# A change to a kernel

A Trainium2 kernel in raw Bass. Each change is traced through the code before it is run; then its result is given, and at the end why.

## The inputs

From the reference program:

~~~python
D_MODEL = 2048
BATCH = 1
SEQ = 512
DEPTH = 1
DEC_BATCH = 8
DEC_SEQ = 1
PAST_LEN = 4096
PAGE_SIZE = 128
A_HEADS = 8
A_KV_HEADS = 2
A_HEAD_DIM = 128
A_WIDTH = A_HEADS * A_HEAD_DIM
IDX_HEADS = 16
IDX_DIM = 64
TOPK_MAX = 256
Q_BLOCK = 128
B_HEADS = 8
B_KDIM = 128
B_VDIM = 128
B_WIDTH = B_HEADS * B_VDIM
CONV_W = 4
CONV_DIM = 2 * B_HEADS * B_KDIM + B_WIDTH
GDN_CHUNK = 64
NORM_EPS = 1e-6
_SPLIT_SIZES = (A_WIDTH, A_KV_HEADS * A_HEAD_DIM, A_KV_HEADS * A_HEAD_DIM, IDX_HEADS * IDX_DIM, IDX_DIM, IDX_HEADS, A_WIDTH,
                CONV_DIM, B_HEADS, B_HEADS, B_WIDTH, D_MODEL, D_MODEL)
N_IN = sum(_SPLIT_SIZES)
kernel_name = 'dsa_gdn_parallel_hybrid_step'
_drawn_inputs = setup_inputs
def setup_inputs(seed: int = 0) -> dict:
    key = jax.random.key(seed)
    ks = jax.random.split(key, 24)
    f32 = jnp.float32
    n_pages = PAST_LEN // PAGE_SIZE
    n_used = DEC_BATCH * n_pages
    n_pool = n_used + max(1, n_used // 4)
    def nrm(k, shape, s=1.0):
        return jax.random.normal(k, shape, f32) * s
    x_prompt = nrm(ks[0], (BATCH, SEQ, D_MODEL))
    x_sample = nrm(ks[1], (DEC_BATCH, DEC_SEQ, D_MODEL))
    cache_k = nrm(ks[2], (DEPTH, n_pool, PAGE_SIZE, A_KV_HEADS, A_HEAD_DIM))
    cache_v = nrm(ks[3], (DEPTH, n_pool, PAGE_SIZE, A_KV_HEADS, A_HEAD_DIM))
    cache_kidx = nrm(ks[4], (DEPTH, n_pool, PAGE_SIZE, IDX_DIM))
    state_conv = nrm(ks[5], (DEPTH, DEC_BATCH, CONV_W - 1, CONV_DIM))
    state_ssm = nrm(ks[6], (DEPTH, DEC_BATCH, B_HEADS, B_KDIM, B_VDIM), 0.05)
    page_table = jax.random.permutation(ks[7], n_pool)[:n_used].reshape(DEC_BATCH, n_pages).astype(jnp.int32)
    pre_norm = 1.0 + nrm(ks[8], (DEPTH, D_MODEL), 0.02)
    post_norm = 1.0 + nrm(ks[9], (DEPTH, D_MODEL), 0.02)
    w_in = nrm(ks[10], (DEPTH, D_MODEL, N_IN), D_MODEL ** -0.5)
    idx_k_norm = 1.0 + nrm(ks[11], (DEPTH, IDX_DIM), 0.02)
    conv_w = nrm(ks[12], (DEPTH, CONV_W, CONV_DIM), CONV_W ** -0.5)
    a_log = jnp.log(jax.random.uniform(ks[13], (DEPTH, B_HEADS), f32, 1.0, 16.0))
    dt = jnp.exp(jax.random.uniform(ks[14], (DEPTH, B_HEADS), f32, math.log(1e-3), math.log(1e-1)))
    dt_bias = dt + jnp.log(-jnp.expm1(-dt))
    gdn_norm = 1.0 + nrm(ks[15], (DEPTH, B_VDIM), 0.02)
    w_pa = nrm(ks[16], (DEPTH, A_WIDTH, D_MODEL), A_WIDTH ** -0.5)
    w_pb = nrm(ks[17], (DEPTH, B_WIDTH, D_MODEL), B_WIDTH ** -0.5)
    w_o = nrm(ks[18], (DEPTH, D_MODEL, D_MODEL), D_MODEL ** -0.5)
    return {'x_prompt': x_prompt, 'x_sample': x_sample, 'cache_k': cache_k, 'cache_v': cache_v,
            'cache_kidx': cache_kidx, 'state_conv': state_conv, 'state_ssm': state_ssm, 'page_table': page_table,
            'pre_norm': pre_norm, 'post_norm': post_norm, 'w_in': w_in, 'idx_k_norm': idx_k_norm, 'conv_w': conv_w,
            'a_log': a_log, 'dt_bias': dt_bias, 'gdn_norm': gdn_norm, 'w_pa': w_pa, 'w_pb': w_pb, 'w_o': w_o}
def setup_inputs(seed=0):
    import zlib
    import numpy as np
    out = dict(_drawn_inputs(seed))
    spreads = {}
    factors = {}
    for name, (base, spread) in spreads.items():
        noise = np.random.default_rng([zlib.crc32(name.encode()), seed]).standard_normal(out[name].shape)
        drawn = base * np.exp(spread * noise) if base else spread * noise
        out[name] = __import__('jax').numpy.asarray(drawn.astype(out[name].dtype))
    for name, factor in factors.items():
        out[name] = (out[name] * factor).astype(out[name].dtype)
    return out
~~~

## The kernel

This version passes the check below. Parts that the changes do not touch are left out, as marked.

~~~python
from contextlib import ExitStack
import concourse.bass as bass
from concourse import mybir
ALU = mybir.AluOpType
ACT = mybir.ActivationFunctionType
F32 = mybir.dt.float32
BF16 = mybir.dt.bfloat16
F16 = mybir.dt.float16
I32 = mybir.dt.int32
U32 = mybir.dt.uint32
AX = mybir.AxisListType.X
P = 128
D = 2048
KT = D // P
NP = 512
NS = 8
T = NP + NS
HALF = T // 2
TT = NP // P
TOK = [P] * TT + [NS]
HD = 128
AH, AKV = 8, 2
GRP = AH // AKV
# ... lines 24 to 33 left out
TAKEN = -3.0e38
# ... lines 35 to 43 left out
U_K, U_V, U_QI = 8, 10, 12
U_BQ, U_BK, U_BV = 8, 16, 24
G_B, G_H, G_C, G_A, G_D, G_G, G_Z, G_E, G_F = 0, 20, 28, 60, 68, 72, 88, 92, 124
L_F = 108
W_SC = 256.0
X_SC = 16.0
UNSC = 1.0 / (W_SC * X_SC)
def tok(t):
    return slice(t * P, t * P + TOK[t])
def build(nc, x_prompt, x_sample, cache_k, cache_v, cache_kidx, state_conv, state_ssm, page_table, pre_norm,
          post_norm, w_in, idx_k_norm, conv_w, a_log, dt_bias, gdn_norm, w_pa, w_pb, w_o,
          y_p, y_s, k_p, v_p, kidx_p, conv_p, ssm_p, k_s, v_s, kidx_s, conv_s, ssm_s):
    with ExitStack() as ctx:
        def sb(name, shape, dt=F32):
            return ctx.enter_context(nc.sbuf_tensor(name, shape, dt))
        def sem(name):
            return ctx.enter_context(nc.semaphore(name))
        hT = sb("hT", [P, KT, 2, T], F16)
        raw = sb("raw", [P, 2, KT, P])
        wsp = sb("wsp", [P, 2, 2, KT, P], F16)
        UA = sb("UA", [P, 20, T])
        UB = sb("UB", [P, 32, T])
        idx = sb("idx", [P, TT, NP])
        UAf = UA[:, :, :].rearrange("p a b -> p (a b)")
        UBf = UB[:, :, :].rearrange("p a b -> p (a b)")
        idf = idx[:, :, :].rearrange("p a b -> p (a b)")
        hTf = hT[:, :, :, :].rearrange("p a s b -> p (a s b)").bitcast(F32)
        UA16 = UAf[:, 0:8 * T].bitcast(F16).rearrange("p (k s n) -> p k s n", k=8, s=2)
        UBq16 = UBf[:, U_BQ * T:(U_BQ + 8) * T].bitcast(F16).rearrange("p (k s n) -> p k s n", k=8, s=2)
        mT16 = UBf[:, 16 * T:32 * T].bitcast(F16).rearrange("p (k s n) -> p k s n", k=16, s=2)
# ... lines 74 to 78 left out
        parT = sb("parT", [P, 113])
        stT = sb("stT", [P, 24, 24])
# ... lines 81 to 83 left out
        kIT = sb("kIT", [P, T])
# ... lines 85 to 99 left out
        qm = sb("qm", [P, 1088])
# ... lines 101 to 103 left out
        top8 = sb("top8", [P, TT, 8])
# ... lines 105 to 117 left out
        g_pre = parT[:, 0:16]
        gdn_g = parT[:, 112:113]
        def conv_col(j, tile):
            return parT[:, 16 + 24 * j + tile:17 + 24 * j + tile]
# ... lines 122 to 135 left out
        QS = UAf[:, U_QI * T:U_QI * T + 8 * T]
# ... lines 137 to 144 left out
        QS = UAf[:, U_QI * T:U_QI * T + 8 * T]
        Lb = QS[:, 0:1024].rearrange("p (r n) -> p r n", r=2)
        PTs = QS[:, 1024:2048].rearrange("p (r n) -> p r n", r=2)
        KTs = QS[:, 2048:2562].rearrange("p (n c) -> p n c", n=2)
        kv_sel = QS[:, 2562:2562 + 1536].rearrange("p (s h c) -> p s h c", s=3, h=2)
        Ls = idf[0:64, 0:257]
        PTs_s = idf[:, 512:640].rearrange("p (h c) -> p h c", h=2)
        tmpS = idf[:, 640:704]
        kd = idf[:, 0:512].rearrange("p (c n) -> p c n", c=4)
        vb = idf[:, 512:1024].rearrange("p (c n) -> p c n", c=4)
        Ds = idf[:, 1024:1536].rearrange("p (c n) -> p c n", c=4)
        atT = idf[:, 1536:2048].rearrange("p (c n) -> p c n", c=4)
        R2 = UAf[:, U_K * T:U_K * T + 4 * T]
        Mb = [R2[:, 512 * i:512 * i + 512].rearrange("p (c n) -> p c n", c=4) for i in range(4)]
        Yt = qm[:, 0:512].rearrange("p (c n) -> p c n", c=4)
        outn = qm[:, 512:1024].rearrange("p (c n) -> p c n", c=4)
# ... lines 161 to 165 left out
        nrm = [idf[:, 0:T], idf[:, T:2 * T], idf[:, 2 * T:3 * T], qm[:, 0:T]]
        cvt = kIT[:, :]
        gate = [kIT[:, :], stT[:, :, :].rearrange("p a b -> p (a b)")[:, 0:T]]
        win = gsm[:, :, :].rearrange("p a b -> p (a b)")[:, 0:264].rearrange("p (c t) -> p c t", c=24)
        gate_e = [UBf[:, 0:T], UBf[:, T:2 * T]]
        gate_m = [idf[:, 0:T], idf[:, T:2 * T]]
        gate_d = nc.dram_tensor("gates", (2, KT, P, T), F32).ap()
        Sld = [idf[:, 512 * i:512 * i + 512].rearrange("p (r n) -> p r n", r=4) for i in range(4)]
# ... lines 174 to 180 stand in the diff
        Yo = UAf[:, 0:5 * D].rearrange("p (t d) -> p t d", t=5)
        xf = UBf[:, 0:4 * D].rearrange("p (t d) -> p t d", t=4)
        xfs = hTf[:, 0:D]
        postb = hTf[:, D:2 * D]
        osq = hTf[:, 2 * D:3 * D]
        pj = [ctx.enter_context(nc.psum_tensor(f"pj{i}", [P, 2, 512], F32)) for i in range(2)]
# ... lines 187 to 192 left out
        w_hi, w_lo, x_tmp, x_hi = sem("w_hi"), sem("w_lo"), sem("x_tmp"), sem("x_hi")
# ... lines 194 to 197 left out
        proj_done, proj_evac, y_evac = sem("proj_done"), sem("proj_evac"), sem("y_evac")
# ... lines 199 to 203 left out
        cnt_part, cnt_all, srch, topk = sem("cnt_part"), sem("cnt_all"), sem("srch"), sem("topk")
# ... lines 205 to 212 left out
        cv_ps, cv_sb, cv_out, cv_acc, cv_silu, cv_step = (sem(n) for n in (
            "cv_ps", "cv_sb", "cv_out", "cv_acc", "cv_silu", "cv_step"))
        nq_sq, nq_ps, nq_rt, nq_done = sem("nq_sq"), sem("nq_ps"), sem("nq_rt"), sem("nq_done")
# ... lines 216 to 225 left out
        waited = sem("waited")
# ... lines 227 to 229 left out
        mrg, g_nt_in = sem("mrg"), sem("g_nt_in")
        z_silu, gated = sem("z_silu"), sem("gated")
# ... lines 232 to 236 left out
            def link(ins):
                n[0] += 1
                ins.then_inc(s, 1)
                eng.wait_ge(s, n[0])
# ... lines 241 to 251 left out
        def zb_group(z):
            return G_D + z if z < 4 else G_Z + z - 4
# ... lines 254 to 257 left out
        def _(sp):
# ... lines 259 to 267 left out
            sp.dma_start(conv_s[0, :, 0:2, :], state_conv[0, :, 1:3, :]).then_inc(cv_out, 16)
            def load(slot, src, dst=None):
                sp.dma_start(raw[:, slot, :, :] if dst is None else dst, src).then_inc(w_in_s[slot], 16)
            def split_free(v):
                sp.wait_ge(w_lo, v)
                sp.sem_inc(waited, 1)
            def in_loads(i, base, col, first=0):
                for u in range(first, 4):
                    split_free(4 * i + (base + u - 1))
                    load(u % 2, w_in_v[:, :, bass.ds(col + P * u + 4 * P * i, P)])
# ... lines 278 to 280 left out
            with sp.Fori(1, 5) as i:
                in_loads(i, 0, C_Q)
            with sp.Fori(0, 2) as i:
                in_loads(i, G_H, C_GB)
            with sp.Fori(0, 8) as i:
                in_loads(i, G_C, C_ZA)
            with sp.Fori(0, 2) as i:
                in_loads(i, G_A, C_GB + 8 * P)
            in_loads(0, G_D, C_ZB)
            with sp.Fori(0, 4) as i:
                in_loads(i, G_G, C_GA)
            in_loads(0, G_Z, C_ZB + 4 * P)
            def merge_load(i, j):
                col = 4 * P * i + P * j
                split_free(4 * i + (G_E + j - 1))
                load(j % 2, pa_v[:, :, bass.ds(col, P)], raw[:, j % 2, 0:8, :])
                load(j % 2, pb_v[:, :, bass.ds(col, P)], raw[:, j % 2, 8:16, :])
            def gates_back(i, j, used):
                if used is not None:
                    sp.wait_ge(y_evac, used)
                    sp.sem_inc(waited, 1)
                n = 4 * i + j
                for br, dst in ((0, gate[j % 2]), (1, gate_m[j % 2])):
                    sp.dma_start(dst.unsqueeze(1), gate_d[br, bass.ds(n, 1)].rearrange("n p t -> p n t")).then_inc(gate_in[j % 2], 16)
# ... lines 305 to 308 left out
            sp.wait_ge(gated, 16)
# ... lines 310 to 314 left out
            with sp.Fori(1, 4) as i:
# ... lines 316 to 318 left out
            with sp.Fori(0, 4) as i:
# ... lines 320 to 322 left out
            sp.wait_ge(y_evac, 32)
# ... lines 324 to 334 left out
        def _(pool):
# ... lines 336 to 366 left out
            g.memset(qm[:, :], 0.0).then_inc(consts, 1)
            g.memset(ab[:, :, :], 0.0).then_inc(consts, 1)
            g.memset(small[:, 0:20], 1.0).then_inc(consts, 1)
            g.memset(Y[:, :, NPG:NPG + 1], TAKEN).then_inc(consts, 1)
# ... lines 371 to 407 left out
            for n in range(AH * TT):
                L = P * (n % TT + 1)
# ... lines 410 to 430 left out
        def _(pe):
# ... lines 432 to 466 left out
            def project_step(pair, slot, rhs, k, k0=0, kn=KT):
                for ws, xs in ((0, 0), (0, 1), (1, 0)):
                    for half in range(2):
                        m = te.matmul(pj[pair][:, half, 0:HALF], wsp[:, slot, ws, k0 + k, :],
                                      rhs[:, k, xs, half * HALF:half * HALF + HALF],
                                      start=(k == 0 and ws + xs == 0), stop=(k == kn - 1 and ws == 1))
                if k == kn - 1:
                    m.then_inc(proj_done, 1)
            def project(pair, slot, rhs, k0=0, kn=KT):
                for k in range(kn):
                    project_step(pair, slot, rhs, k, k0, kn)
            def parts(group_of):
                step = [0]
                def part(n):
                    for x in range(n):
                        f, k = divmod(step[0], KT)
                        step[0] += 1
                        if k == 0:
                            pe.wait_ge(w_lo, group_of(f) + 1)
                            pe.wait_ge(proj_evac, group_of(f))
# ... lines 487 to 489 left out
            zb_part = parts(zb_group)
            def tiles_b(i, first):
                for u in range(4):
                    pe.wait_ge(w_lo, 4 * i + (u + 1))
                    if not (first and u < 2):
                        pe.wait_ge(proj_evac, 4 * i + (u - 1))
                    project(u % 2, u % 2, hT)
            tiles_b(0, True)
            with pe.Fori(1, 5) as i:
                tiles_b(i, False)
            pe.wait_ge(proj_evac, 20)
            pe.wait_ge(kiT_sb, 2)
            for t in range(5):
# ... lines 503 to 505 left out
                for c in range(4):
                    m = te.transpose(mb[t % 2][0:n, c * P:c * P + P], UA[:, U_K + c, tok(t)], ident[:, :])
                m.then_inc(kv_ps, 1)
            te.matmul(mb[2][:, 0:64], swap[:, :], UA[:, U_QI:U_QI + 8, NP:T], start=True, stop=True).then_inc(q_swap, 1)
# ... lines 510 to 513 left out
            for n in range(48):
# ... lines 515 to 517 left out
                lo = 64 * (hh % 2)
                te.matmul(mb[n % 4][:, 0:P * (t + 1)], UA[lo:lo + 64, U_QI + hh // 2, tok(t)],
                          kIT[lo:lo + 64, 0:P * (t + 1)], start=True, stop=True).then_inc(idx_ps, 1)
# ... lines 521 to 531 left out
            def kidx_score(b):
# ... lines 533 to 535 left out
                for c in range(16):
                    m = te.matmul(pj[0][:, b % 2, 32 * c:32 * c + 32], kTp[b % 2][:, c, :], qblk[:, b, :],
# ... lines 538 to 545 left out
            pe.wait_ge(proj_evac, G_C)
            for b in range(NS):
                m = te.matmul(pj[1][:, 0, 16 * b:16 * b + 16], kIT[0:64, NP + b:NP + b + 1].broadcast_to([64, P]),
# ... lines 549 to 555 left out
            with pe.Fori(0, 8) as i:
                for u in range(4):
                    pe.wait_ge(w_lo, 4 * i + (G_C + u + 1))
                    pe.wait_ge(proj_evac, 4 * i + (G_C + u - 1))
                    project(u % 2, u % 2, hT)
# ... lines 561 to 589 left out
            pe.wait_ge(proj_evac, G_A)
            def logits(n):
# ... lines 592 to 594 left out
                te.matmul(mb[n % 2][:, 0:P * (t + 1)], UA[:, h, tok(t)], UA[:, U_K + h // GRP, 0:P * (t + 1)],
# ... lines 596 to 603 left out
            def probs_v(n):
# ... lines 605 to 608 left out
                c0 = (h // GRP) * HD
                for l in range(t + 1):
                    m = te.matmul(pj[0][:, n % 2, 0:P], vn[:, l, c0:c0 + HD], PTs[:, n % 2, l * P:l * P + P],
# ... lines 612 to 627 left out
            pe.wait_ge(proj_evac, G_D)
            for b in range(NS):
                pe.wait_ge(kv_in[b % 3], 32 * (b // 3 + 1))
                if b >= 2:
                    pe.wait_ge(sk_sb, b - 1)
                for n in range(AKV):
                    for half in range(2):
# ... lines 635 to 643 stand in the diff
            te.transpose(mb[2][:, 0:64], Ls[:, 0:P], ident[0:64, 0:64])
            te.transpose(mb[2][:, 64:128], Ls[:, P:2 * P], ident[0:64, 0:64])
            te.matmul(mb[2][:, 128:192], Ls[:, 256:257].broadcast_to([64, P]), ident[0:64, 0:64],
# ... lines 647 to 664 left out
            def head_sums(n):
# ... lines 666 to 668 left out
                for half in range(2):
                    m = te.matmul(pj[0][:, half, 0:HALF], ones[:, :], nrm[n % 4][:, half * HALF:half * HALF + HALF],
                                  start=True, stop=True)
# ... lines 672 to 678 stand in the diff
            te.matmul(mb[2][:, 32:64], ones[:, :], gv[:, 0, 0:32], start=True, stop=True).then_inc(dec_ps, 1)
            pe.wait_ge(dec_v, 2)
            for h in range(BH):
# ... lines 682 to 685 left out
                for c in range(TT):
                    te.transpose(mb[0][:, c * P:c * P + P], UB[:, U_BK + h, tok(c)], ident[:, :])
                    te.transpose(mb[1][:, c * P:c * P + P], UB[:, U_BV + h, tok(c)], ident[:, :])
                    te.matmul(mb[3][:, c * P:c * P + P], UB[:, U_BK + h, tok(c)], UB[:, U_BK + h, tok(c)],
                              start=True, stop=True)
                    m = te.matmul(pj[0][:, 0, c * P:c * P + P], UB[:, U_BQ + h, tok(c)], UB[:, U_BK + h, tok(c)],
# ... lines 692 to 700 left out
                for c in range(TT):
                    m = te.transpose(pj[0][:, 1, c * P:c * P + P], outn[:, c, :], ident[:, :])
# ... lines 703 to 726 left out
                for c in range(TT):
                    e = TT * h + c
                    if c:
                        pe.wait_ge(c_s, e)
                        te.matmul(mb[0][:, c * P:c * P + P], UB[:, U_BK + h, tok(c)], Sst, start=True, stop=True).then_inc(c_ks, 1)
# ... lines 732 to 740 left out
                    if c:
                        m = te.matmul(pj[0][:, 0, c * P:c * P + P], UB[:, U_BQ + h, tok(c)], Sst, start=True, stop=True)
# ... lines 743 to 754 left out
            zb_part(8)
            for q in range(16):
# ... lines 757 to 761 left out
                zb_part(1)
# ... lines 763 to 765 left out
            zb_part(8)
            pe.wait_ge(s_tsb, 2)
            for q in range(16):
                pe.wait_ge(s_vx, q + 1)
                if q >= 2:
                    pe.wait_ge(s_new, q - 1)
                te.matmul(mb[2 + q % 2][:, :], kns, vexp[q % 2].rearrange("p r n -> p (r n)"),
                          start=True, stop=True).then_inc(s_op, 1)
# ... lines 774 to 793 stand in the diff
            pe.wait_ge(y_evac, 32)
            def out_T(i, j, first):
                pe.wait_ge(proj_evac, 4 * i + (93 + j))
                if not (first and j < 2):
# ... lines 798 to 800 left out
                te.transpose(mb[2 + j % 2][0:NS, 0:P], oT[j % 2][:, NP:T], ident[:, :]).then_inc(oT_ps, 1)
            def out_tiles(i, first):
                for u in range(4):
                    pe.wait_ge(w_lo, 4 * i + (L_F + u + 1))
                    if not (first and u < 2):
                        pe.wait_ge(proj_evac, 4 * i + (92 + u - 1))
                    project(u % 2, u % 2, mT16)
                    if not (first and u == 0):
                        if u:
                            out_T(i, u - 1, first)
# ... lines 811 to 813 left out
            with pe.Fori(1, 4) as i:
# ... lines 815 to 817 left out
        def _(act):
# ... lines 819 to 833 left out
            def hi(slot, arrived, freed, i=None):
                act.wait_ge(w_in_s[slot], arrived)
                if freed is not None:
# ... lines 837 to 852 left out
            sc.activation(kIT[:, 0:NP], mb[1][:, :], ACT.Copy).then_inc(kiT_sb, 1)
            sc.activation(kIT[:, NP:T], mb[2][:, 0:NS], ACT.Copy).then_inc(kiT_sb, 1)
            def evac(dst, pair, done, func=ACT.Copy):
                act.wait_ge(proj_done, done)
                sc.activation(dst.rearrange("p (h n) -> p h n", h=2), pj[pair][:, :, 0:HALF], func, scale=UNSC).then_inc(proj_evac, 1)
            def gate_out_tile(f, place, before=2):
                x = f - before
# ... lines 860 to 864 left out
                act.wait_ge(proj_evac, done)
                act.dma_start(gate_d[1 - f // 16, f % 16], place).then_inc(gate_out[f % 2], 16)
            def zb_out(z):
                done = zb_group(z) + 1
                evac(UA[:, U_QI + z, :], 1, done)
                hi(z % 2, 16 * ((done + 1) // 2 + 1) + (16 if z >= 6 else 0), done)
            def evac_in(U, i, g0, u0):
                for u in range(4):
                    evac(U[:, bass.ds(4 * i + (u0 + u), 1), :].rearrange("p a b -> p (a b)"), u % 2, 4 * i + (g0 + u + 1))
                    hi(u % 2, 32 * i + 16 * ((g0 + u + 2) // 2 + 1), 4 * i + (g0 + u + 1))
            with act.Fori(0, 5) as i:
                evac_in(UA, i, G_B, 0)
# ... lines 877 to 894 left out
            for n in range(48):
                L = P * (n // 16 + 2)
# ... lines 897 to 899 left out
                sc.activation(rel[:, n % 4, 0:L], mb[n % 4][:, 0:L], ACT.Relu).then_inc(idx_relu, 1)
# ... lines 901 to 913 left out
            with act.Fori(0, 2) as i:
                evac_in(UB, i, G_C, 0)
            with act.Fori(2, 8) as i:
                for u in range(4):
                    done = 4 * i + (G_C + u + 1)
                    act.wait_ge(proj_done, done)
                    act.sem_inc(waited, 1)
                    sc.activation(win[:, bass.ds(4 * i + (u - 8), 1), :].rearrange("p a b -> p (a b)"),
                                  pj[u % 2][:, 1, HALF - 11:HALF], ACT.Copy, scale=UNSC)
                    tile = UB[:, bass.ds(4 * i + u, 1), :].rearrange("p a b -> p (a b)")
                    sc.activation(tile.rearrange("p (h n) -> p h n", h=2), pj[u % 2][:, :, 0:HALF], ACT.Copy, scale=UNSC).then_inc(proj_evac, 1)
                    hi(u % 2, 32 * i + 16 * ((G_C + u + 2) // 2 + 1), done)
                    act.wait_ge(cv_acc, 4 * i + (u - 7))
                    act.sem_inc(waited, 1)
                    sc.activation(tile, cvt, ACT.Silu).then_inc(cv_silu, 1)
            act.wait_ge(cv_silu, 24)
# ... lines 930 to 936 left out
            for n in range(NI + 1):
                if n < NI:
                    L = P * (n % TT + 1)
                    act.wait_ge(lg_max, n + 1)
                    sc.activation(Lb[:, n % 2, 0:L], Lb[:, n % 2, 0:L], ACT.Exp, bias=nm[:, n % 2:n % 2 + 1], scale=A_SCALE,
                                  accum_out=sm[:, n % 2:n % 2 + 1]).then_inc(p_exp, 1)
                if n >= 1:
                    m = n - 1
                    L = P * (m % TT + 1)
# ... lines 946 to 948 left out
                    sc.activation(PTs[:, m % 2, 0:L], mb[2 + m % 2][:, 0:L], ACT.Copy).then_inc(pt_sb, 1)
                if n < NI and n % TT == 3:
                    gate_out_tile(8 + n // TT, gate[0], 1)
            for b in range(NS):
# ... lines 953 to 955 left out
                link(sc.activation(KTs[:, :, 0:256], mb[b % 2][:, :].rearrange("p (n c) -> p n c", n=2), ACT.Copy))
                sc.activation(KTs[:, :, 256:257], UA[:, U_K:U_K + 2, NP + b:NP + b + 1], ACT.Copy).then_inc(sk_sb, 1)
            act.wait_ge(s_max, 1)
            sc.activation(Ls, Ls, ACT.Exp, bias=cols[0:64, 16:17], scale=A_SCALE, accum_out=cols[0:64, 17:18]).then_inc(s_exp, 1)
            act.wait_ge(sp_ps, 1)
# ... lines 961 to 971 stand in the diff
                act.dma_start(conv_s[0, :, 2, 512 * q:512 * q + 512], rows[3:11, :]).then_inc(cv_out, 16)
            act.wait_ge(cv_out, 16 + 32 * 6)
            def norms(n0, n1):
                for b in range(n0, n1, 4):
                    for n in range(b, b + 4):
# ... lines 977 to 984 stand in the diff
                                      scale=1.0 if n < 16 else 1.0 / HD).then_inc(nq_rt, 1)
                    act.wait_ge(nq_rt, nq_ln(b + 3))
# ... lines 987 to 989 left out
            zb_out(3)
# ... lines 991 to 999 left out
            for h in range(BH):
# ... lines 1001 to 1005 left out
                sc.activation(atT, pj[0][:, 1, :].rearrange("p (c n) -> p c n", c=4), ACT.Copy).then_inc(g_nt, 1)
# ... lines 1007 to 1011 left out
                gate_out_tile(16 + 2 * h, gate[0], 2 if h else 1)
# ... lines 1013 to 1016 left out
                sc.activation(UB[:, U_BQ + h, 0:NP], mb[2][:, :], ACT.Copy).then_inc(g_out, 1)
                act.wait_ge(c_s, TT * h + TT)
                act.dma_start(ssm_p[0, 0, h], Sst).then_inc(ssm_out, 16)
                gate_out_tile(16 + 2 * h + 1, gate[1])
# ... lines 1021 to 1024 left out
            for q in range(16):
# ... lines 1026 to 1028 left out
                if q == 11:
                    zb_out(4)
            act.wait_ge(s_bcs, 1)
            sc.activation(gsm[:, 7, :], mb[0][:, 0:64], ACT.Exp).then_inc(s_kq, 1)
# ... lines 1033 to 1038 stand in the diff
                if q < 16:
                    if q >= 4:
                        act.wait_ge(S_out[q % 4], 16 * (q // 4))
# ... lines 1042 to 1046 left out
                    h, b0 = m // 2, 4 * (m % 2)
                    act.wait_ge(s_new, m + 1)
                    act.dma_start(ssm_s[0, b0:b0 + 4, h].rearrange("b k v -> k b v"), Sld[m % 4]).then_inc(S_out[m % 4], 16)
# ... lines 1050 to 1059 stand in the diff
                for j in range(4):
                    act.wait_ge(gate_in[j % 2], 64 * i + 32 * (j // 2 + 1))
                    for g_ in (gate, gate_m):
                        sc.activation(g_[j % 2], g_[j % 2], ACT.Sigmoid).then_inc(gate_sig, 1)
                    hi(j % 2, 64 * i + (W0 + 32 * ((j + 2) // 2 + 1) - (16 if last and j >= 2 else 0)), 8 * i + (G_E + 2 * j + 2))
            with act.Fori(0, 3) as i:
# ... lines 1066 to 1068 left out
            def outs(i, first, last):
                for u in range(4):
                    if not (first and u < 2):
# ... lines 1072 to 1076 left out
            with act.Fori(1, 3) as i:
# ... lines 1078 to 1089 left out
        def _(dve):
# ... lines 1091 to 1099 left out
            link(ve.tensor_copy(parT[:, :], mb[0][:, 0:113]))
            ve.tensor_scalar(g_pre, g_pre, X_SC, None, ALU.mult).then_inc(parT_sb, 1)
            def lo(slot, n):
                dve.wait_ge(w_hi, n)
                ve.scalar_tensor_tensor(out=wsp[:, slot, 1, :, :].rearrange("p k n -> p (k n)"),
                                        in0=raw[:, slot, :, :].rearrange("p k n -> p (k n)"), scalar=W_SC,
                                        in1=wsp[:, slot, 0, :, :].rearrange("p k n -> p (k n)"),
                                        op0=ALU.mult, op1=ALU.subtract).then_inc(w_lo, 1)
            dve.wait_ge(parT_ps, 2)
            for c in range(2):
                ve.tensor_copy(stT[:, 12 * c:12 * c + 12, :].rearrange("p a b -> p (a b)"), mb[2 + c][:, 0:288]).then_inc(parT_sb, 1)
# ... lines 1111 to 1118 left out
            def x_lo(e):
# ... lines 1120 to 1122 left out
                ve.tensor_tensor(hT[:, 4 * q:4 * q + 4, 1, tok(t)], xtmp[:, e % 2, :, 0:n], hT[:, 4 * q:4 * q + 4, 0, tok(t)],
                                 ALU.subtract).then_inc(xT_sb, 1)
# ... lines 1125 to 1136 left out
            lo(0, 1)
            lo(1, 2)
            dve.wait_ge(x_hi, 1)
            ve.scalar_tensor_tensor(out=wa16[:, 1, :, :].rearrange("p k n -> p (k n)"), in0=wa.rearrange("p k n -> p (k n)"),
                                    scalar=W_SC, in1=wa16[:, 0, :, :].rearrange("p k n -> p (k n)"),
                                    op0=ALU.mult, op1=ALU.subtract).then_inc(xT_sb, 1)
# ... lines 1143 to 1164 left out
            with dve.Fori(0, 5) as i:
                for u in range(4):
                    lo(u % 2, 4 * i + (u + 3))
            dve.wait_ge(q_swap, 1)
            qs = UA[:, U_QI:U_QI + 8, NP:T].rearrange("p m b -> p b m")
# ... lines 1170 to 1176 left out
            qmd = qm[:, :].rearrange("p (c x) -> p c x", x=68)
            for b in range(NS):
                for n in range(AKV):
                    ve.tensor_copy(qmd[:, 2 * b + n, 0:GRP], UA[:, n * GRP:n * GRP + GRP, NP + b])
            for n in range(48):
                t, hh = n // 16 + 1, n % 16
                L = P * (t + 1)
                dve.wait_ge(idx_relu, n + 1)
                w = ab[:, t, 64 + hh:65 + hh]
                if hh == 0:
                    ve.tensor_scalar(idx[:, t, 0:L], rel[:, n % 4, 0:L], w, None, ALU.mult).then_inc(idx_acc, 1)
                else:
                    dve.wait_ge(idx_acc, n)
                    ve.scalar_tensor_tensor(out=idx[:, t, 0:L], in0=rel[:, n % 4, 0:L], scalar=w, in1=idx[:, t, 0:L],
                                            op0=ALU.mult, op1=ALU.add).then_inc(idx_acc, 1)
            for b in range(NS + 1):
                dve.wait_ge(ks_ps, b + 1)
                if b < NS:
                    link(ve.scalar_tensor_tensor(out=wsum.rearrange("p (c h) -> p c h", h=IH),
                                                 in0=pj[0][:, b % 2, :].rearrange("p (c h) -> p c h", h=IH), scalar=0.0,
# ... lines 1197 to 1200 left out
                    lo(b % 2, G_H + b + 3)
                else:
                    link(ve.scalar_tensor_tensor(out=wsum[:, 0:P].rearrange("p (b h) -> p b h", h=IH),
                                                 in0=pj[1][:, 0, 0:P].rearrange("p (b h) -> p b h", h=IH), scalar=0.0,
# ... lines 1205 to 1223 left out
            ve.tensor_reduce(part, ge3, AX, ALU.add).then_inc(cnt_part, 1)
            dve.wait_ge(cnt_all, 1)
            link(ve.tensor_scalar(sgn, mb[0][:, 0:NS], SEL_S - 0.5, None, ALU.is_gt))
# ... lines 1227 to 1233 stand in the diff
                                     ALU.bitwise_or).then_inc(srch, 1)
                    dve.wait_ge(srch, s + 1)
                    ve.tensor_tensor(thr, cand_i[:, :].bitcast(F32), sgn, ALU.mult).then_inc(srch, 1)
                    dve.wait_ge(srch, s + 2)
# ... lines 1238 to 1254 stand in the diff
                    dve.wait_ge(srch, s + 4)
                    ve.tensor_scalar(m_i[:, :], dif, 0.0, bit_f[:, bass.ds(4 * i + u, 1)], ALU.is_gt, ALU.mult).then_inc(srch, 1)
                    dve.wait_ge(srch, s + 5)
# ... lines 1258 to 1284 stand in the diff
            link(ve.tensor_tensor(thm, thm, thr_i[:, :].bitcast(F32), ALU.add))
            link(ve.tensor_scalar(fac, fac, 1.2e-38, None, ALU.mult))
            link(ve.tensor_tensor(thm, thm, fac, ALU.max))
# ... lines 1288 to 1303 left out
            def rank_of(src):
                link(ve.tensor_tensor_scan(incl, rs17, mb[3][:, 0:NS * 17], 0.0, ALU.mult, ALU.add))
                link(ve.tensor_tensor(incl, incl, mb[3][:, 0:NS * 17], ALU.subtract))
# ... lines 1307 to 1339 left out
            for t in range(1, TT):
                L = P * (t + 1)
                m = ve.tensor_scalar(idx[:, t, 0:L], idx[:, t, 0:L], TAKEN, NEG, ALU.not_equal, ALU.mult)
# ... lines 1343 to 1345 left out
            for n in range(NI + 2):
                if n < NI:
                    t = n % TT
                    L = P * (t + 1)
# ... lines 1350 to 1352 left out
                    link(ve.tensor_tensor_reduce(Lb[:, n % 2, 0:L], mb[n % 2][:, 0:L], idx[:, t, 0:L], 1.0, NEG, ALU.add,
# ... lines 1354 to 1359 left out
                if n >= 2:
                    m = n - 2
                    dve.wait_ge(pv_ps, m + 1)
                    ve.tensor_copy(UA[:, m // TT, tok(m % TT)], pj[0][:, m % 2, 0:P]).then_inc(pv_sb, 1)
                if n >= 5 and n % TT == 1:
# ... lines 1365 to 1371 stand in the diff
            link(ve.tensor_scalar(f2, fl, 1.0, -NEG, ALU.subtract, ALU.mult))
            link(ve.tensor_scalar(fl, fl, NEG, None, ALU.mult))
            link(ve.tensor_tensor(Ls[:, 255:256], Ls[:, 255:256], fl, ALU.add))
            link(ve.tensor_tensor(Ls[:, 256:257], Ls[:, 256:257], f2, ALU.add))
            link(ve.tensor_reduce(cols[0:64, 20:21], Ls, AX, ALU.max))
# ... lines 1377 to 1379 left out
            ve.tensor_scalar(Ls, Ls, cols[0:64, 17:18], None, ALU.mult).then_inc(s_p, 1)
            dve.wait_ge(sp_sb, 1)
            tS = tmpS.rearrange("p (b h) -> p b h", b=NS)
            for n in range(AKV):
                ve.tensor_tensor(tS[:, :, n * GRP:n * GRP + GRP], tS[:, :, n * GRP:n * GRP + GRP],
                                 UA[:, U_V + n, NP:T].unsqueeze(2).broadcast_to([P, NS, GRP]), ALU.mult)
            link(ve.memset(cols[:, 60:62], 0.0))
            dve.wait_ge(so_ps, NS)
            ve.tensor_tensor(UA[:, 0:8, NP:T].rearrange("p h b -> p b h"), mb[3][:, 0:64].rearrange("p (b h) -> p b h", b=NS),
                             tS, ALU.add).then_inc(so_sb, 1)
            def norm_mul(n):
                dve.wait_ge(nq_rt, nq_ln(n) + 4)
                dst = UB[:, U_BQ + n, :] if n < 16 else UB[:, U_BQ + n - 16, :]
# ... lines 1393 to 1400 stand in the diff
            link(ve.tensor_tensor(g3, ab[:, :, 80:88], dtb.unsqueeze(1).broadcast_to([P, 5, BH]), ALU.add))
            link(ve.tensor_scalar(gv[:, 0, :], gv[:, 3, :], -1.0, None, ALU.mult))
            ve.tensor_tensor(gv[:, 1, :], gv[:, 3, :], gv[:, 0, :], ALU.max).then_inc(dec_a, 1)
# ... lines 1404 to 1412 left out
            ve.tensor_tensor(kdec[:, 0:32], etot[:, 0:32], cum[:, 0:32], ALU.subtract).then_inc(dec_a, 1)
# ... lines 1414 to 1420 left out
            for h in range(BH):
                dve.wait_ge(g_row, h + 1)
                link(ve.tensor_tensor(Di, mb[2][:, :].rearrange(c4, c=4), hc(cum, h), ALU.subtract))
                ve.tensor_scalar(Di, Di, 0.0, None, ALU.max).then_inc(g_nt_in, 1)
                if h:
                    lo(1, G_G + 2 * h + 2)
# ... lines 1427 to 1436 left out
                ve.tensor_tensor(outn, pj[0][:, 0, :].rearrange(c4, c=4), Di, ALU.mult).then_inc(g_at, 1)
# ... lines 1438 to 1446 left out
                for c in range(TT):
# ... lines 1448 to 1455 left out
                    if c == 2:
                        lo(0, G_G + 2 * h + 3)
# ... lines 1458 to 1463 left out
                    else:
# ... lines 1465 to 1467 left out
                        ve.scalar_tensor_tensor(out=outn[:, c, :], in0=pj[0][:, 0, c * P:c * P + P], scalar=ecum[:, e:e + 1],
# ... lines 1469 to 1471 left out
            lo(1, G_G + 2 * BH + 2)
# ... lines 1473 to 1476 left out
            kS = UB[:, U_BK:U_BK + 8, NP:T]
            qS = UB[:, U_BQ:U_BQ + 8, NP:T]
            vS = UB[:, U_BV:U_BV + 8, NP:T]
# ... lines 1480 to 1488 left out
            lo(0, G_Z + 3)
# ... lines 1490 to 1492 left out
            link(ve.tensor_tensor(vv.rearrange(h8, h=BH), vS, vv.rearrange(h8, h=BH), ALU.subtract))
            link(ve.tensor_tensor(vv, vv, bt, ALU.mult))
# ... lines 1495 to 1501 stand in the diff
                    lo(0, G_Z + 5)
                dve.wait_ge(s_op, q + 1)
# ... lines 1504 to 1507 left out
                                                in1=mb[2 + q % 2][:, r * P:r * P + P], op0=ALU.mult, op1=ALU.add)
                m.then_inc(s_new, 1)
# ... lines 1510 to 1535 stand in the diff
                    dve.wait_ge(mrg, 12 * i + (3 * j + 2))
                    d16 = mT16[:, bass.ds(4 * i + j, 1), :, :]
                    ve.tensor_scalar(d16[:, :, 0, :].rearrange("p a b -> p (a b)"), m1, UNSC * X_SC, None, ALU.mult).then_inc(mrg, 1)
                    dve.wait_ge(mrg, 12 * i + (3 * j + 3))
                    ve.scalar_tensor_tensor(out=d16[:, :, 1, :].rearrange("p a b -> p (a b)"), in0=m1, scalar=UNSC * X_SC,
                                            in1=d16[:, :, 0, :].rearrange("p a b -> p (a b)"),
                                            op0=ALU.mult, op1=ALU.subtract).then_inc(y_evac, 1)
                    dve.wait_ge(y_evac, 8 * i + (2 * j + 2))
                    lo(j % 2, 4 * i + (G_E + j + 3))
            with dve.Fori(0, 4) as i:
                merge(i)
            def back(i, last):
                for u in range(4):
                    if not (last and u >= 2):
                        lo(u % 2, 4 * i + (L_F + u + 3))
                    dve.wait_ge(oT_ps, 4 * i + (u + 1))
                    col = P * u + 4 * P * i
                    ve.tensor_copy(Yo[:, 0:4, bass.ds(col, P)], mb[u % 2][:, :].rearrange("p (t n) -> p t n", t=4))
                    ve.tensor_copy(Yo[0:NS, 4, bass.ds(col, P)], mb[2 + u % 2][0:NS, 0:P]).then_inc(oT_sb, 1)
            with dve.Fori(0, 3) as i:
# ... lines 1556 to 1569 left out
_OUTS = [(1, NP, D), (NS, 1, D), (1, 1, NP, AKV, HD), (1, 1, NP, AKV, HD), (1, 1, NP, ID), (1, 1, CONV - 1, CD),
# ... lines 1571 to 1588 left out
~~~

## The check

Each version is built for the chip and then run in the instruction-level simulator with its race detector on. The run must end, and the outputs must be finite and agree with the reference within bounds. A version can fail by a data race, a semaphore race, a deadlock, NaN or inf, wrong values, a read of memory that it has not written, or a refusal by the build. The simulator fills memory that was never written with NaN and refuses most reads of bytes that still belong to an earlier tile.

## Change 1, to the kernel above

~~~diff
--- before.py
+++ after.py
@@ -174,7 +174,7 @@
         vexp = [R2[0:64, 512 * i:512 * i + 512].rearrange("p (r n) -> p r n", r=4) for i in range(2)]
         kns = gv[0:64, 8:12, :].rearrange("p a b -> p (a b)")[:, 0:P]
         kqs = gv[:, 1:5, :].rearrange("p a b -> p (a b)")[:, 0:P].rearrange("p (e t) -> p e t", t=2)
-        gtmp = idf[:, 0:T]
+        gtmp = qm[:, T:2 * T]
         m1 = idf[:, 2 * T:3 * T]
         m2b = qm[:, 0:T]
         oT = [idf[:, 0:T], idf[:, T:2 * T]]
@@ -635,9 +635,10 @@
                         m = te.transpose(mb[b % 2][:, n * 256 + half * P:n * 256 + half * P + P],
                                          kv_sel[:, b % 3, half, n * HD:n * HD + HD], ident[:, :])
                 m.then_inc(sk_ps, 1)
+                zb_part(2)
                 pe.wait_ge(sk_sb, b + 1)
                 for n in range(AKV):
-                    m = te.matmul(pj[1][0:64, 0, 0:257], qm[:, (2 * b + n) * 64:(2 * b + n) * 64 + 64], KTs[:, n, :],
+                    m = te.matmul(pj[0][0:64, 0, 0:257], qm[:, (2 * b + n) * 64:(2 * b + n) * 64 + 64], KTs[:, n, :],
                                   start=(b == 0 and n == 0), stop=(b == NS - 1 and n == AKV - 1))
                 m.then_inc(sl_ps, 1)
             pe.wait_ge(s_p, 1)
@@ -672,7 +673,7 @@
                 m.then_inc(nq_ps, 1)
             for n in range(16):
                 head_sums(n)
-                zb_part(4)
+                zb_part(4 if n < 8 else 2)
             pe.wait_ge(nq_done, 16)
             pe.wait_ge(dec_v, 1)
             te.matmul(mb[2][:, 0:32], tri_le[:, :], gv[:, 0, 0:32], start=True, stop=True)
@@ -774,20 +775,22 @@
                 if 4 <= q < 12:
                     zb_part(4)
             pe.wait_ge(s_new, 16)
+            pe.wait_ge(w_lo, G_E + 1)
+            pe.wait_ge(proj_evac, G_E)
+            pe.wait_ge(gated, 8)
             for n in range(16, 24):
                 head_sums(n)
+                project_step(1, 0, UA16, n - 16, 0, 8)
             pe.wait_ge(gated, 16)
-            pe.wait_ge(proj_evac, G_E)
             def merge(i, first):
                 for j in range(4):
                     before = not (first and j == 0)
-                    pe.wait_ge(w_lo, 4 * i + (G_E + j + 1))
                     if before:
+                        pe.wait_ge(w_lo, 4 * i + (G_E + j + 1))
                         pe.wait_ge(y_evac, 8 * i + (2 * j - 1))
-                    project(0, j % 2, UA16, 0, 8)
-                    if before:
+                        project(1, j % 2, UA16, 0, 8)
                         pe.wait_ge(y_evac, 8 * i + 2 * j)
-                    project(1, j % 2, UBq16, 8, 8)
+                    project(0, j % 2, UBq16, 8, 8)
             merge(0, True)
             with pe.Fori(1, 4) as i:
                 merge(i, False)
@@ -961,11 +964,10 @@
             link(sc.activation(tmpS, mb[2][:, 128:192], ACT.Copy))
             sc.activation(PTs_s.rearrange("p h c -> p (h c)"), mb[2][:, 0:128], ACT.Copy).then_inc(sp_sb, 1)
             act.wait_ge(so_sb, 1)
+            zb_out(0)
             for q in range(6):
                 act.wait_ge(cv_ps, q + 1)
-                if q == 4:
-                    act.wait_ge(cv_out, 16 + 32 * 4)
-                rows = R2[0:11, 512 * (q % 4):512 * (q % 4) + 512]
+                rows = R2[0:11, 512 * q:512 * q + 512] if q < 4 else UA[0:11, U_QI + q + 2, 0:512]
                 sc.activation(rows, mb[q % 2][0:11, :], ACT.Copy).then_inc(cv_sb, 1)
                 act.wait_ge(cv_sb, q + 1)
                 act.dma_start(conv_p[0, 0, :, 512 * q:512 * q + 512], rows[0:3, :]).then_inc(cv_out, 16)
@@ -977,8 +979,8 @@
                         if n >= 4:
                             act.wait_ge(nq_done, n - 3)
                         sc.activation(nrm[n % 4], UB[:, U_BQ + n % 16, :], ACT.Square).then_inc(nq_sq, 1)
-                    if 0 < b < 16:
-                        zb_out(b // 4 - 1)
+                    if b in (4, 8):
+                        zb_out(b // 4)
                     for n in range(b, b + 4):
                         act.wait_ge(nq_ps, n + 1)
                         sc.activation(nrm[n % 4].rearrange("p (h n) -> p h n", h=2), pj[0][:, :, 0:HALF], ACT.Ln, bias=eps_c,
@@ -1033,6 +1035,11 @@
             act.wait_ge(s_tps, 1)
             sc.activation(kns, mb[2][0:64, 0:P], ACT.Copy).then_inc(s_tsb, 1)
             sc.activation(gsm[0:64, 0:2, :].rearrange("p a b -> p (a b)"), mb[2][0:64, P:2 * P], ACT.Copy).then_inc(s_tsb, 1)
+            def silu_z(c0):
+                for c in range(c0, c0 + 8):
+                    z = UB[:, c, :] if c < 8 else UA[:, U_QI + c - 8, :]
+                    sc.activation(z, z, ACT.Silu).then_inc(z_silu, 1)
+            silu_z(0)
             for q in range(16 + 2):
                 if q in (4, 10):
                     zb_out(5 if q == 4 else 6)
@@ -1050,10 +1057,8 @@
             for r in range(4):
                 act.wait_ge(S_out[r], 16 * 4)
             zb_out(7)
+            silu_z(8)
             norms(16, 24)
-            for c in range(16):
-                z = UB[:, c, :] if c < 8 else UA[:, U_QI + c - 8, :]
-                sc.activation(z, z, ACT.Silu).then_inc(z_silu, 1)
             act.wait_ge(gated, 16)
             W0 = 16 * (G_E // 2)
             def merge(i, last):
@@ -1227,7 +1232,26 @@
             link(ve.tensor_scalar(sgn, sgn, 2.0, -1.0, ALU.mult, ALU.add))
             for t in range(1, TT):
                 dve.wait_ge(idx_mask, t)
-            def search(i, conv):
+            def convolve(i, u):
+                c = 4 * i + (u - 8)
+                chan = UB[:, bass.ds(4 * i + u, 1), :].rearrange("p a b -> p (a b)")
+                def w_conv(j):
+                    return parT[:, bass.ds(4 * i + (16 + 24 * j + u - 8), 1)]
+                dve.wait_ge(proj_evac, 4 * i + (G_C + u + 1))
+                dve.sem_inc(waited, 1)
+                if not (type(c) is int and c == 0):
+                    dve.wait_ge(cv_silu, c)
+                    dve.sem_inc(waited, 1)
+                ve.tensor_scalar(cvt, chan, w_conv(3), None, ALU.mult).then_inc(cv_step, 1)
+                for j in range(3):
+                    d = 3 - j
+                    dve.wait_ge(cv_step, 6 * c + (2 * j + 1))
+                    ve.scalar_tensor_tensor(out=cvt[:, d:NP], in0=chan[:, 0:NP - d], scalar=w_conv(j), in1=cvt[:, d:NP],
+                                            op0=ALU.mult, op1=ALU.add).then_inc(cv_step, 1)
+                    ve.scalar_tensor_tensor(out=cvt[:, NP:T], in0=stT[:, bass.ds(c, 1), j::3].rearrange("p a b -> p (a b)"),
+                                            scalar=w_conv(j), in1=cvt[:, NP:T], op0=ALU.mult,
+                                            op1=ALU.add).then_inc(cv_step if j < 2 else cv_acc, 1)
+            def search(i, conv, first):
                 for u in range(4):
                     s = 6 * (4 * i + u)
                     ve.tensor_tensor(cand_i[:, :], thr_i[:, :], bit_i[:, bass.ds(4 * i + u, 1)].broadcast_to([P, NS]),
@@ -1238,17 +1262,21 @@
                     ve.tensor_tensor(ge3, Yf, thr.unsqueeze(2).broadcast_to([P, NS, NPG + 1]), ALU.is_ge).then_inc(srch, 1)
                     dve.wait_ge(srch, s + 3)
                     ve.tensor_reduce(part, ge3, AX, ALU.add).then_inc(cnt_part, 1)
-                    if u % 2 == 0:
-                        for t in range(1, TT):
-                            e = 6 * (2 * i + u // 2) + 2 * (t - 1)
-                            L = P * (t + 1)
-                            ve.max(top8[:, t, :], idx[:, t, 0:L]).then_inc(topk, 1)
-                            dve.wait_ge(topk, e + 1)
-                            dve.sem_inc(waited, 1)
-                            ve.match_replace(out=idx[:, t, 0:L], in_to_replace=top8[:, t, :], in_values=idx[:, t, 0:L],
-                                             imm_value=TAKEN).then_inc(topk, 1)
-                            dve.wait_ge(topk, e + 2)
-                            dve.sem_inc(waited, 1)
+                    for x, t in ((0, 3),) if u % 2 == 0 else ((1, 1), (2, 2)):
+                        e = 6 * (2 * i + u // 2) + 2 * x
+                        L = P * (t + 1)
+                        ve.max(top8[:, t, :], idx[:, t, 0:L]).then_inc(topk, 1)
+                        dve.wait_ge(topk, e + 1)
+                        dve.sem_inc(waited, 1)
+                        ve.match_replace(out=idx[:, t, 0:L], in_to_replace=top8[:, t, :], in_values=idx[:, t, 0:L],
+                                         imm_value=TAKEN).then_inc(topk, 1)
+                        dve.wait_ge(topk, e + 2)
+                        dve.sem_inc(waited, 1)
+                    if conv and not (first and u == 0):
+                        if u:
+                            convolve(i, u - 1)
+                        else:
+                            convolve(i - 1, 3)
                     dve.wait_ge(cnt_all, 4 * i + (u + 2))
                     ve.scalar_tensor_tensor(out=dif, in0=mb[0][:, 0:NS], scalar=SEL_S - 0.5, in1=sgn,
                                             op0=ALU.subtract, op1=ALU.mult).then_inc(srch, 1)
@@ -1258,27 +1286,12 @@
                     ve.tensor_tensor(thr_i[:, :], thr_i[:, :], m_i[:, :], ALU.bitwise_or).then_inc(srch, 1)
                     dve.wait_ge(srch, s + 6)
                     lo(u % 2, 4 * i + (G_C + u + 3))
-                    if conv:
-                        c = 4 * i + (u - 8)
-                        chan = UB[:, bass.ds(4 * i + u, 1), :].rearrange("p a b -> p (a b)")
-                        def w_conv(j):
-                            return parT[:, bass.ds(4 * i + (16 + 24 * j + u - 8), 1)]
-                        dve.wait_ge(proj_evac, 4 * i + (G_C + u + 1))
-                        ve.tensor_scalar(cvt, chan, w_conv(3), None, ALU.mult).then_inc(cv_step, 1)
-                        for j in range(3):
-                            d = 3 - j
-                            dve.wait_ge(cv_step, 6 * c + (2 * j + 1))
-                            ve.scalar_tensor_tensor(out=cvt[:, d:NP], in0=chan[:, 0:NP - d], scalar=w_conv(j), in1=cvt[:, d:NP],
-                                                    op0=ALU.mult, op1=ALU.add).then_inc(cv_step, 1)
-                            ve.scalar_tensor_tensor(out=cvt[:, NP:T], in0=stT[:, bass.ds(c, 1), j::3].rearrange("p a b -> p (a b)"),
-                                                    scalar=w_conv(j), in1=cvt[:, NP:T], op0=ALU.mult,
-                                                    op1=ALU.add).then_inc(cv_step if j < 2 else cv_acc, 1)
-                        dve.wait_ge(cv_silu, 4 * i + (u - 7))
-                        dve.sem_inc(waited, 1)
             with dve.Fori(0, 2) as i:
-                search(i, False)
-            with dve.Fori(2, 8) as i:
-                search(i, True)
+                search(i, False, False)
+            search(2, True, True)
+            with dve.Fori(3, 8) as i:
+                search(i, True, False)
+            convolve(7, 3)
             link(ve.tensor_scalar(fac, sgn, 0.0, None, ALU.is_lt))
             link(ve.tensor_scalar(dif, fac, 0.7 * 2.0 ** -23, None, ALU.mult))
             link(ve.tensor_tensor(thm, thr_i[:, :].bitcast(F32), dif, ALU.mult))
@@ -1365,7 +1378,7 @@
                     x = n // TT - 1
                     lo(x % 2, G_A + x + 3)
             dve.wait_ge(sl_ps, NS)
-            link(ve.tensor_copy(Ls, pj[1][0:64, 0, 0:257]))
+            link(ve.tensor_copy(Ls, pj[0][0:64, 0, 0:257]))
             fl, f2 = cols[0:64, 18:19], cols[0:64, 19:20]
             link(ve.tensor_tensor(cols[0:64, 8:16], cols[0:64, 0:8], cgt[0:64, :], ALU.mult))
             link(ve.tensor_reduce(fl, cols[0:64, 8:16], AX, ALU.add))
@@ -1393,8 +1406,8 @@
                 sc_ = A_SCALE if n < 8 else (1.0 if n < 16 else gdn_g)
                 ve.scalar_tensor_tensor(out=dst, in0=dst, scalar=sc_, in1=nrm[n % 4], op0=ALU.mult, op1=ALU.mult).then_inc(nq_done, 1)
             for n in range(16):
-                if n in (4, 8, 12):
-                    lo((n // 4 - 1) % 2, G_D + n // 4 + 2)
+                if n in (0, 4, 8):
+                    lo(n // 4 % 2, G_D + n // 4 + 3)
                 norm_mul(n)
             lo(1, G_D + 6)
             g3 = gv[:, 3, :].rearrange("p (t h) -> p t h", t=5)
@@ -1495,7 +1508,19 @@
             link(ve.tensor_tensor(qk, qk, vv, ALU.mult))
             link(ve.tensor_tensor(bt, kq_ps[:, :, 1], eg, ALU.mult))
             ve.tensor_tensor(qS, bt.rearrange(h8, h=BH), qk.rearrange(h8, h=BH), ALU.add).then_inc(s_vn, 1)
+            def gate_z(c):
+                dve.wait_ge(z_silu, c + 1)
+                dst = UA[:, c, :] if c < 8 else UB[:, U_BQ + c - 8, :]
+                z = UB[:, c, :] if c < 8 else UA[:, U_QI + c - 8, :]
+                d16 = UA16[:, c] if c < 8 else UBq16[:, c - 8]
+                link(ve.tensor_tensor(gtmp, dst, z, ALU.mult))
+                link(ve.tensor_scalar(d16[:, 0, :], gtmp, X_SC, None, ALU.mult))
+                ve.scalar_tensor_tensor(out=d16[:, 1, :], in0=gtmp, scalar=X_SC, in1=d16[:, 0, :],
+                                        op0=ALU.mult, op1=ALU.subtract).then_inc(gated, 1)
+                dve.wait_ge(gated, c + 1)
             for q in range(16):
+                if q % 2:
+                    gate_z(q // 2)
                 if q == 3:
                     lo(1, G_Z + 4)
                 if q == 12:
@@ -1510,26 +1535,17 @@
             lo(1, G_Z + 6)
             for n in range(16, 24):
                 norm_mul(n)
-            dve.wait_ge(nq_done, 24)
-            for c in range(16):
-                dve.wait_ge(z_silu, c + 1)
-                dst = UA[:, c, :] if c < 8 else UB[:, U_BQ + c - 8, :]
-                z = UB[:, c, :] if c < 8 else UA[:, U_QI + c - 8, :]
-                d16 = UA16[:, c] if c < 8 else UBq16[:, c - 8]
-                link(ve.tensor_tensor(gtmp, dst, z, ALU.mult))
-                link(ve.tensor_scalar(d16[:, 0, :], gtmp, X_SC, None, ALU.mult))
-                ve.scalar_tensor_tensor(out=d16[:, 1, :], in0=gtmp, scalar=X_SC, in1=d16[:, 0, :],
-                                        op0=ALU.mult, op1=ALU.subtract).then_inc(gated, 1)
-                dve.wait_ge(gated, c + 1)
+                dve.wait_ge(nq_done, n + 1)
+                gate_z(n - 8)
             h2 = "p (h n) -> p h n"
             def merge(i):
                 for j in range(4):
                     dve.wait_ge(proj_done, 8 * i + (G_E + 2 * j + 1))
                     dve.wait_ge(gate_sig, 8 * i + (2 * j + 1))
-                    ve.tensor_tensor(m1.rearrange(h2, h=2), pj[0][:, :, 0:HALF], gate[j % 2].rearrange(h2, h=2), ALU.mult).then_inc(y_evac, 1)
+                    ve.tensor_tensor(m1.rearrange(h2, h=2), pj[1][:, :, 0:HALF], gate[j % 2].rearrange(h2, h=2), ALU.mult).then_inc(y_evac, 1)
                     dve.wait_ge(proj_done, 8 * i + (G_E + 2 * j + 2))
                     dve.wait_ge(gate_sig, 8 * i + (2 * j + 2))
-                    ve.tensor_tensor(m2b.rearrange(h2, h=2), pj[1][:, :, 0:HALF], gate_m[j % 2].rearrange(h2, h=2), ALU.mult).then_inc(mrg, 1)
+                    ve.tensor_tensor(m2b.rearrange(h2, h=2), pj[0][:, :, 0:HALF], gate_m[j % 2].rearrange(h2, h=2), ALU.mult).then_inc(mrg, 1)
                     dve.wait_ge(y_evac, 8 * i + (2 * j + 1))
                     dve.wait_ge(mrg, 12 * i + (3 * j + 1))
                     ve.tensor_tensor(m1, m1, m2b, ALU.add).then_inc(mrg, 1)
~~~

### Trace

1. Hunks in order.
- `gtmp` moves from `idf[:, 0:T]` to `qm[:, 520:1040]`.
- PE sample attention: adds `zb_part(2)` per b; the score group moves from `pj[1]` to `pj[0][0:64, 0, 0:257]`.
- PE `head_sums` loop: `zb_part(4 if n < 8 else 2)`.
- PE tail: the first branch-A merge projection is interleaved with head sums in `pj[1]`; the merge pairs swap.
- ACT: `zb_out(0)` after `so_sb`; `rows` for q=4,5 go to UA tiles 18 and 19; `zb_out(1)` and `zb_out(2)` at b=4 and 8.
- ACT: `silu_z(0)` before the state loop, `silu_z(8)` straight after `zb_out(7)`.
- DVE: `convolve` one step late, `top8` rounds redistributed, search split into 2 + static 2 + 3..7.
- DVE: `Ls` from `pj[0]`; `lo` at n=0,4,8; `gate_z` in the q loop and the norm loop; merge reads swapped.

2. `gtmp`: `qm` has 1088 columns, so 520:1040 fits. `nrm[3]` and `m2b` are 0:520, hence disjoint. `outn` is 512:1024, read by PE transposes in the earlier head loop; PE reaches `s_op` only after them and they complete in program order. `Sld` covers all of `idf`, which is why the old place could not serve inside the q loop. Lines 161 to 165 are left out.

3. ZB step count: 8 tiles x 16 = 128. Formerly 16x4 = 64 ran by the end of the head sums. Now 8x2 + 8x4 + 8x2 = 64. The later half starts at the same step.

4. Does the new ZB schedule deadlock? f=0 needs `w_lo` 69, which DVE gives at n=29 (x=6). `zb_out(0)` waits `proj_done` 69, reached after b=7. f=1 covers head sums 0 to 3 and needs `proj_evac` 69. ACT at b=4 finishes its squares once `nq_done` is 4, then `zb_out(1)` takes `proj_done` 70. DVE `lo` gives 71, 72, 73, 74 at n=0, 4, 8 and after, each following the matching `hi`. f=3 needs `w_lo` 72 and `proj_evac` 71, both available at b=8. No cycle is found.

5. Scores in `pj[0]`, half 0: who used that bank last? `probs_v(30)` writes `pj[0][:, 0, 0:P]`, and DVE reads it at its n=32 (m=30), raising `pv_sb` to 31. PE waits shown before the first score matmul are `proj_evac` 68, `kv_in`, `w_lo` 69 and `sk_sb` 1. `w_lo` 69 is from DVE n=29. `proj_evac` and `sk_sb` come from ACT, whose latest printed DVE dependence is `lg_max` 32 at DVE n=31, before the m=30 copy. So the shown lines do not order that DVE read before the PE write. Lines 605 to 608 and 612 to 627 are left out and could hold a `pv_sb` wait. This stays open, as a possible PSUM race.

6. Other uses of `pj[0]`: DVE copies `Ls` before `so_sb`, and ACT starts `norms` after `so_sb`, so `head_sums(0)` follows the copy.

7. Conv rows: UA 18 and 19 overlap `kv_sel` (QS 2562:4098). PE finished that reading before `so_ps`, and ACT waits `so_sb`. `zb_out(6)` reuses UA 18 only after `cv_out` 208. Closed.

8. Convolution, i=2, u=1: `convolve(2,0)` has c=0 and no `cv_silu` wait. i=3, u=0: `convolve(2,3)` has c=3 and waits `cv_silu` 3. Last: `convolve(7,3)` has c=23. Each raises `cv_step` by 1+2+2+1 = 6, matching 6c. ACT at tile u waits the previous tile's `cv_acc`, which DVE raises in step u before `lo(u)`, and that `lo` needs only ACT's `hi` of tile u. No cycle. `cvt` reuse is closed by `cv_silu` c. The removed last `cv_silu` 24 wait still stands in ACT.

9. Top-k: e is 6x(pair) + 0 for t=3, then 2 and 4 for t=1,2; six increments a pair. Counts match.

10. Merge: `w_lo` 93 is from `lo(0, G_Z + 5)` at q=12; `proj_evac` 92 is from `zb_out(7)`; `gated` 8 is from q=15. `start` at k=0 falls once in each `pj[1]` half; head sums use other banks. At j≥1, `y_evac` 2j-1 frees `pj[1]` and 2j frees `pj[0]`. `gated` 16 closes the last `Ln` read of `pj[0]`.

11. `gate_z(n - 8)` for n=16..23 works on UB tile 8+n-16, just written by `norm_mul(n)`, with `nq_done` n+1 awaited. Closed.

12. `silu_z(8)` directly after `zb_out(7)`: is there a wait between write and read? `zb_out(7)` writes `UA[:, 19, :]` by ACT `evac`, incrementing `proj_evac` to 92. Then `hi(1, ..., 92)` runs. Then c=8..15 run Silu with no wait; c=15 reads `UA[:, U_QI + 7, :]`, tile 19. No printed ACT line waits `proj_evac` 92. The call to `hi` waits weight arrival (`w_in_s`) and is passed 92 as `freed`; the printed loads follow `w_lo`, which does not depend on that evacuation.

13. The old order put `norms(16, 24)` between them. That block contains `act.wait_ge(nq_rt, nq_ln(b + 3))`, a wait on ACT's own later completions. ACT is strict FIFO, so this also covered the z7 evacuation. The move takes that cover away.

14. Does a same-engine read after write need a wait? The Trainium skill's DVE page says the pipeline flush does not make it safe, and its Bass-level practice is a semaphore. This kernel follows that on ACT too: the `nq_rt` wait and the self-wait `act.wait_ge(cv_silu, 24)`. Seven other Silus lie between, which makes stale data unlikely in time but supplies no order. An unseen self-wait or explicit drain in `hi` (part of 837 to 852) would close it.

15. z0 to z6 are covered: PE waited `proj_evac` 91 for f=7, and ACT later waits `s_new`, which follows PE's `s_op`.

16. Weighing: arithmetic, counters and deadlock paths hold. Two accesses lose their order on the printed lines: the score matmul over the m=30 PSUM read (met first), and Silu c=15 over z7's evacuation. Either would be reported as a data race; hidden lines could still close them. The forecast is a data race.

Verdict before the run: it fails with a data race (chance of passing: 30 in 100).

### Result

The version failed with a data race.

~~~text
RaceCondition: Single-core race (core 0)
READ(UA) without proper synchronization with prior op WRITE(UA) which is Activation instruction #738, but this READ is only synchronized with Activation instructions through #723.
Prior Instruction I-13114 : ACT Activation wait:S[proj_done]>=92 out=[dt.float32@UA_set+9880:[[10400, 128], [1, 520]]] in=[dt.float32@pj1_set:[[1024, 128], [512, 2], [1, 260]], 0, 0.000244140625, 0] func=ActivationFunctionType.Copy  update:S[proj_evac]++1
Current Instruction I-13125 : ACT Activation out=[dt.float32@UA_set+9880:[[10400, 128], [1, 520]]] in=[dt.float32@UA_set+9880:[[10400, 128], [1, 520]], 0, 1, 0] func=ActivationFunctionType.Silu  update:S[z_silu]++1
~~~

## Trying a fix

Step 12 found this. I-13114 is the z7 evacuation, Activation #738, writing tile 19 at 9880 = 19 x 520 and raising `proj_evac` to 92; I-13125 is the c=15 Silu, ordered only through #723. A wait for 92 between `zb_out(7)` and `silu_z(8)` supplies the order.

~~~diff
--- before.py
+++ after.py
@@ -1058,4 +1058,5 @@
                 act.wait_ge(S_out[r], 16 * 4)
             zb_out(7)
+            act.wait_ge(proj_evac, G_E)
             silu_z(8)
             norms(16, 24)
~~~

`zb_group(7) + 1` is 92, which is `G_E`, so the wait covers the z7 write. That evacuation precedes the wait and needs nothing after it, so no deadlock follows. Later `proj_evac` increments come from ACT behind the wait. No counter changes. The run got beyond the score matmul of step 5, so a hidden wait likely orders that. The remaining risk is a race or wrong value in the gating, norm or merge tail, which ran little or not at all before the stop. Chance of passing: 87 in 100.

The patched version passed the check.

The passing run bears out the cause and the patch, and step 5's matmul and the merge tail met no error; it was not run on a chip. The patch cures the fault and keeps every line of the change. The wait is placed earlier than the race needs: the Silus for c=8 to 14 read earlier tiles, yet now wait too. A wait just before c=15 would do. No hunk was tested alone.

## Why change 1 failed

A same-engine read needs a wait or an explicit drain that covers the earlier write; the message applies that rule to ACT, and queue order did not satisfy it. Before the change, the `nq_rt` wait in `norms(16, 24)` protected the Silus. Harm on a chip is unclear: the Trainium skill's VectorE page found that one intervening DVE operation removes such stale reads, but that was not measured for this ScalarE sequence.

The trace in hindsight. The forecast was right. Step 12 decided it, and step 13 named the cover that the move removed.

Step 8 is false in "ACT at tile u waits the previous tile's `cv_acc`": the printed wait is 4i + (u - 7) = c + 1, its own tile's, so 1 at i=2, u=0, raised by `convolve(2, 0)`.

Of the two accesses in step 16, the run reported only the Silu pair. Step 5 left the score matmul open on left-out lines; the patched version keeps it and met no race, so in the simulator something unprinted likely orders it. Step 14's doubt about a self-wait in `hi` is settled: none covered the write.

To carry over. When a block is moved ahead of another on the same engine, list the waits inside the block it jumps, and check that each read in the moved block is still ordered after the earlier write of its bytes.
